# A change to a kernel

A Trainium2 kernel in raw Bass. Each change is traced through the code before it is run; then its result is given, and at the end why.

## The inputs

From the reference program:

~~~python
D_MODEL = 1024
BATCH = 1
SEQ = 512
DEPTH = 1
FOX_HEADS = 4
FOX_HEAD_DIM = D_MODEL // 16
RET_HEADS = 4
RET_HEAD_DIM = D_MODEL // 16
GDN_HEADS = 4
GDN_HEAD_DIM = D_MODEL // 8
FOX_WIDTH = FOX_HEADS * FOX_HEAD_DIM
RET_WIDTH = RET_HEADS * RET_HEAD_DIM
GDN_WIDTH = GDN_HEADS * GDN_HEAD_DIM
D_MIX = FOX_WIDTH + RET_WIDTH + GDN_WIDTH
Q_BLOCK = 128
RET_CHUNK = 128
GDN_CHUNK = 64
CONV_WIDTH = 4
RET_ANGLE_BASE = 10000.0
N_GROUPS = 4
EXPERTS_PER_GROUP = 8
TOP_K_EXPERTS = 2
EXPERT_FF = D_MODEL // 4
NORM_EPS = 1e-6
IN_SPLITS = (FOX_WIDTH, FOX_WIDTH, FOX_WIDTH, FOX_HEADS,
             RET_WIDTH, RET_WIDTH, RET_WIDTH, RET_WIDTH,
             GDN_WIDTH, GDN_WIDTH, GDN_WIDTH, GDN_WIDTH, GDN_HEADS, GDN_HEADS)
D_IN = sum(IN_SPLITS)
kernel_name = "hybrid_fox_retnet_gdn_hmoe"
F32 = jnp.float32
~~~

The reference program's inputs, by name, type and shape:

~~~text
x: float32 [1, 512, 1024]
norm1_w: float32 [1, 1024]
w_in: float32 [1, 1024, 3852]
fox_forget_bias: float32 [1, 4]
gdn_conv_w: float32 [1, 4, 1536]
gdn_a_log: float32 [1, 4]
gdn_dt_bias: float32 [1, 4]
gdn_norm_w: float32 [1, 128]
w_out: float32 [1, 1024, 1024]
norm2_w: float32 [1, 1024]
router_group_w: float32 [1, 1024, 4]
router_group_b: float32 [1, 4]
router_expert_w: float32 [1, 1024, 32]
router_expert_b: float32 [1, 4, 8]
expert_w1: float32 [1, 4, 8, 1024, 256]
expert_w3: float32 [1, 4, 8, 1024, 256]
expert_w2: float32 [1, 4, 8, 256, 1024]
final_norm_w: float32 [1024]
~~~

## The kernel

This version passes the check below. Parts that the changes do not touch are left out, as marked.

~~~python
from contextlib import ExitStack
import math
import numpy as np
import concourse.bass as bass
from concourse import mybir
F32 = mybir.dt.float32
F32R = mybir.dt.float32r
I32 = mybir.dt.int32
U32 = mybir.dt.uint32
ACT = mybir.ActivationFunctionType
ALU = mybir.AluOpType
AX_X = mybir.AxisListType.X
P = 128
D = 1024
S = 512
T = S // P
KC = D // P
HK = KC // 2
NH = 4
HD = 64
GW = NH * P
EPS = 1e-6
NG = 4
EG = 8
NE = NG * EG
FF = 256
CAP = 64
PAIRS = NE // 2
NEG = -1e30
LEVELS = 6
FQ, FK, FV, FFG = 0, 256, 512, 768
RQ, RK, RV, RG = 772, 1028, 1284, 1540
GQ, GK, GV, GZ, GA, GB = 1796, 2308, 2820, 3332, 3844, 3848
WMAX = 260
GROUPS = [("n", "zb", GZ + 260, 260), ("n", "fv", FV, 260),
# ... lines 36 to 39 left out
GIDX = {g[1]: i for i, g in enumerate(GROUPS)}
NIN = len(GROUPS)
NOUT = 4
GR_IN = 2 * NIN
GR = GR_IN + 2 * NOUT
AFTER = {g: [] for g in range(GR_IN)}
# ... lines 46 to 63 left out
FOX = [(u // T, u % T) for u in range(NH * T)]
KSTEPS = len(FOX) + 2
WS = {3 * n: n for n in range(1, T)}
OO = {3 * n + 1: n for n in range(T)}
RS = {3 * n + 2: n for n in range(NH)}
RO = {3 * n + 3: n for n in range(NH)}
MT = [2, 3, 0, 1, 4, 5, 6, 7]
PW = [S - j * P for j in range(T)]
POFF = [sum(PW[:j]) for j in range(T)]
def tensor_orders():
# ... lines 74 to 121 left out
    for n in range(NOUT):
        a += [("y", NIN + n, t) for t in range(T)]
    b += [("hT", 0), ("hT", 1), ("lgT",)] + [("hT", c) for c in range(2, KC)] + [("lg",), ("rank",)]
    return a, b
ORDER_A, ORDER_B = tensor_orders()
BANK = {}
for _base, _order in ((0, ORDER_A), (4, ORDER_B)):
    _uses, _at, _held = [0] * 4, 0, None
    for _name in _order:
        if _at % 4 == _held:
# ... lines 132 to 138 left out
CONST = {}
_at = 0
for _name, _n in [("ident", P), ("eps", 1), ("eps128", 1), ("ones", P), ("iota", CAP), ("tok1", T), ("thr", 8),
                  ("desc", NE), ("gdesc", NG), ("rankm", P), ("tri", P), ("strict", P), ("negmask", P), ("nM1", P),
                  ("cos", T * 32), ("sin", T * 32), ("nM", LEVELS * P), ("dm", NH * S)]:
    CONST[_name] = (_at, _n)
    _at += _n
NCONST = _at
NSTAY = CONST["tri"][0]
def constant_table():
    c = np.zeros((P, NCONST), np.float32)
    def put(name, v):
        a, n = CONST[name]
        c[:, a:a + n] = np.asarray(v, np.float32).reshape(P, n)
    r = np.arange(P)
    row, col = r[:, None], r[None, :]
    put("tri", row <= col)
    put("rankm", row < col)
# ... lines 157 to 167 left out
    for h in range(NH):
        rel = np.arange(S)[None, :] - row
        dm.append(np.where(rel >= 0, np.exp(np.maximum(rel, 0) * math.log1p(-(2.0 ** (-5 - h)))), 0.0) * HD ** -0.5)
    put("dm", np.stack(dm, 1))
    lin = (np.arange(HD // 2, dtype=np.float32) / np.float32(HD // 2 - 1)).astype(np.float32)
    inv = (np.float32(1.0) / np.power(np.float32(10000.0), lin).astype(np.float32)).astype(np.float32)
    pos = (np.arange(T)[None, :] * P + row).astype(np.float32)
    ang = (pos[:, :, None] * inv[None, None, :]).astype(np.float32).astype(np.float64)
    put("cos", np.cos(ang))
    put("sin", np.sin(ang))
    put("iota", np.tile(np.arange(CAP), (P, 1)))
    put("tok1", pos + 1)
    put("thr", np.tile(np.arange(8) * CAP, (P, 1)))
    put("desc", np.tile(NE - np.arange(NE), (P, 1)))
    put("gdesc", np.tile(NG - np.arange(NG), (P, 1)))
    put("eps", np.full((P, 1), EPS))
    put("eps128", np.full((P, 1), EPS * P))
    return c
def build(nc, consts, x, n1w, w_in, foxb, convw, alog, dtb, gnw, w_out, n2w, rgw, rgb, rew, reb,
          ew1, ew3, ew2, fnw, out):
    KB = 1024
    BASE = 16512
# ... lines 190 to 192 left out
    RM = R2 + 29 * KB
# ... lines 194 to 199 left out
    with ExitStack() as ctx:
        def at(name, shape, offset, dt=F32):
            return nc.alloc_sbuf_tensor_at(name, shape, dt, offset=BASE + offset)
        def sem(name):
            return ctx.enter_context(nc.semaphore(name))
        arena = ctx.enter_context(nc.sbuf_tensor("arena", [P, (229344 - BASE) // 4 - 16], F32))
        CT = at("CT", [P, NCONST], C0)
        def const(name, *dims):
            a, n = CONST[name]
            v = CT[:, a:a + n]
            return v if not dims else v.rearrange(dims[0], **dims[1])
        tri, ident, strict, negmask = const("tri"), const("ident"), const("strict"), const("negmask")
        ones, eps = const("ones"), const("eps")
        nM = const("nM", "p (l n) -> p l n", dict(l=LEVELS))
        dm = const("dm", "p (h n) -> p h n", dict(h=NH))
# ... lines 215 to 218 left out
        PDT = at("PDT", [P, 4], q0 + 32)
        PAL = at("PAL", [P, 4], q0 + 64)
        PFB = at("PFB", [P, 4], q0 + 96)
        PRB = at("PRB", [P, NG + NE], q0 + 128)
        PCW = at("PCW", [P, 4, 12], q0 + 288)
        PGN = at("PGN", [P, P], q0 + 480)
        assert q0 + 480 + 512 <= R1
        hHi = at("hHi", [P, KC, S], R1, F32R)
        hLo = at("hLo", [P, KC, S], R1 + 16 * KB, F32R)
        gsz = HK * WMAX * 4
        raw = [at(f"raw{i}", [P, HK, WMAX], R2 + i * gsz) for i in range(3)]
# ... lines 230 to 253 left out
        PT = [at(f"PT{i}", [P, T, P], R9 + (16 + 2 * i) * KB) for i in range(2)]
        small = at("small", [P, 1024], R9 + 16 * KB)
        attnT = at("attnT", [P, T, NH, P], R5)
        def pair(name, slot):
            return [at(f"{name}{i}", [P, NH, P], R4 + (slot * 2 + i) * 2 * KB) for i in range(2)]
# ... lines 259 to 276 left out
        def sml(a, n):
            return small[:, a:a + n]
        GAB = sml(0, 32).rearrange("p (t n) -> p t n", t=T)
        FFT = sml(32, 16).rearrange("p (t n) -> p t n", t=T)
# ... lines 281 to 288 left out
        pb = [ctx.enter_context(nc.psum_tensor(f"bank{i}", [P, 512], F32)) for i in range(8)]
# ... lines 290 to 313 left out
        def psum(name):
            return pb[BANK[name][0]]
        def wait_full(e, name):
            b, n = BANK[name]
            e.wait_ge(full[b], n + 1)
        def release(ins, name):
            return ins.then_inc(free[BANK[name][0]], 1)
        tcol = {"v0": 8, "v1": 10, "k0": 4, "k1": 6, "q0": 0, "q1": 2}
        CONVN = {"v0": 0, "v1": 2, "k0": 4, "k1": 6, "q0": 8, "q1": 10}
        x2 = at("x2", [P, T, D], R3)
        SLOT = [113 * KB, 65 * KB, 17 * KB]
        W13_AT = [SLOT[0], SLOT[1] + 16 * KB, SLOT[2]]
        W2_AT = [SLOT[0] + 32 * KB, SLOT[1], SLOT[2] + 32 * KB]
        x2T = at("x2T", [P, KC, S], R3 + 16 * KB)
        sqj = at("sqj", [P, 256], R3 + 32 * KB)
        h2 = at("h2", [P, T, D], R3 + 16 * KB)
        rtA = at("rtA", [P, 1024], R3 + 32 * KB)
        n2b = at("n2b", [P, D], 161 * KB)
        rtB = at("rtB", [P, 1024], R3 + 36 * KB)
        fnb = at("fnb", [P, D], SLOT[0] + 36 * KB)
        rw = at("rw", [P, KC, NG + NE], R3 + 40 * KB)
        n2p = at("n2p", [P, KC], R3 + 40 * KB + KC * (NG + NE) * 4)
        lgs = at("lgs", [P, S], R3 + 38 * KB)
        assert R3 + 40 * KB + KC * (NG + NE + 1) * 4 <= 229344 - BASE
        w13 = [at(f"w13_{i}", [P, 2, 2, KC * FF], W13_AT[i]) for i in range(3)]
        w2 = [at(f"w2_{i}", [P, 2, 2 * D], W2_AT[i]) for i in range(3)]
        xT = at("xT", [P, KC, P], 161 * KB)
        xg = [at(f"xg{i}", [P, D], R3 + (16 + 4 * i) * KB) for i in range(3)]
        oy0 = C0 + -(-NSTAY * 4 // 32) * 32
        oy = [at(f"oy{i}", [P, D], oy0 + 4 * i * KB) for i in range(3)]
        assert oy0 + 12 * KB <= q0
        sa = at("sa", [P, FF], R3 + 28 * KB)
        hid = at("hid", [P, 2, P], R3 + 29 * KB)
        hidT = at("hidT", [P, 2, P], R3 + 30 * KB)
        sel = at("sel", [P, T, 2, CAP], R3 + 36 * KB)
        selw = at("selw", [P, T, 2, CAP], R3 + 38 * KB)
        emp = at("emp", [P, 1], R3 + 31 * KB)
        dst_i = [at(f"dst{i}", [P, 1], R3 + 31 * KB + 32 * (i + 1), I32) for i in range(3)]
        tok_i = [at(f"tok{i}", [P, 1], R3 + 31 * KB + 32 * (i + 4), I32) for i in range(3)]
        dsts = at("dsts", [P, PAIRS], R3 + 31 * KB + 256, I32)
        yt = [at(f"yt{i}", [P, 2, D], SLOT[0] + 8 * KB * i) for i in range(T)]
        jk = at("jk", [P, D], SLOT[0] + 32 * KB)
        rv4 = lambda a, n, w: (rtA if n == 0 else rtB)[:, a:a + T * w].rearrange("p (t n) -> p t n", t=T)
        Wt, rank, oh1, oh2, LG = rv4(0, 0, NE), rv4(128, 0, NE), rv4(256, 0, NE), rv4(384, 0, NE), rv4(512, 0, NG + NE)
        r1 = lambda i: rtA[:, 656 + 4 * i:660 + 4 * i]
        gm, gmx, gsum, gp, m1, m2, mm1, e2, den, gate0, gate1, ss2, r2, ssf, rf = (r1(i) for i in range(15))
        ssp = rtA[:, 740:756]
        Mc = rtA[:, 760:760 + (T + 1) * NE]
        cmax = rtA[:, 720:721]
        npf = rtA[:, 721:722]
        npi = at("npi", [P, 1], R3 + 32 * KB + 4 * 736, I32)
        ml, t32, M32, ge = rv4(0, 1, NE), rv4(128, 1, NE), rv4(256, 1, NE), rv4(384, 1, NG)
        goh, gd, pen, t8 = rv4(400, 1, NG), rv4(416, 1, NG), rv4(432, 1, NG), rtB[:, 448:456]
        h2d = nc.dram_tensor("h2d", [S, D], F32, kind="Internal")
        yd = nc.dram_tensor("yd", [2 * S, D], F32, kind="Internal")
        w1v = ew1[0].rearrange("g e (p c) f -> (g e) p (c f)", c=KC)
        w3v = ew3[0].rearrange("g e (p c) f -> (g e) p (c f)", c=KC)
        w2v = ew2[0].rearrange("g e (p c) d -> (g e) p (c d)", c=2)
        outv = out[0].rearrange("(t p) d -> t p d", p=P)
        s_n2 = sem("s_n2"); s_rw = sem("s_rw"); ss2_done = sem("ss2_done"); h2_done = sem("h2_done"); s_h2d = sem("s_h2d")
        h2p_done = sem("h2p_done"); h2s_done = sem("h2s_done"); rw_ready = sem("rw_ready"); lg_used = sem("lg_used"); ssp_done = sem("ssp_done"); ssp_sum = sem("ssp_sum"); r2_done = sem("r2_done")
        rexp_in = sem("rexp_in"); rexp_done = sem("rexp_done")
        m_done = sem("m_done"); route_done = sem("route_done")
        slots_freed = sem("slots_freed")
        w13_full = [sem(f"w13_full{i}") for i in range(3)]
        w2_full = [sem(f"w2_full{i}") for i in range(3)]
        sel_ready = sem("sel_ready"); idx_full = sem("idx_full"); idx_ready = sem("idx_ready"); gathered = [sem(f"gathered{i}") for i in range(3)]
        xt_full = sem("xt_full"); xt_ready = sem("xt_ready"); up_full = sem("up_full"); sa_ready = sem("sa_ready"); loop_self = sem("loop_self"); next_rank = sem("next_rank"); pool_step = sem("pool_step")
        hid_ready = sem("hid_ready"); ht_full = sem("ht_full"); ht_ready = sem("ht_ready")
        oyA = sem("oyA"); oyB = sem("oyB"); scattered = [sem(f"scattered{i}") for i in range(3)]; s_fn = sem("s_fn")
        s_y = [sem(f"s_y{t}") for t in range(T)]
        acc_done = sem("acc_done"); ssf_done = sem("ssf_done"); fin_done = sem("fin_done")
        def turned_view(a):
            return a.rearrange("q (c p) -> q p c", c=KC)
        def plain_view(a):
            return a.rearrange("q (p c) -> q p c", c=KC)
        def passes(e, unit, start=None, stop=None):
            e.wait_ge(route_done, 1)
            n = e.value_load(npi[0:1, 0:1], min_val=1, max_val=S // CAP)
            with e.Fori(0, n) as p:
                def of(i, s):
                    n0, n12 = p * 6 + i, p * 5 + i
                    return p * PAIRS + i * 3 + s, i * 3 + s, s, n12 if s else n0, n0 + 1 if s == 2 else n12
                if start is not None:
                    start(p)
                with e.Fori(0, 4) as i:
                    for s in range(3):
                        unit(*of(i, s), True, True)
                unit(*of(4, 0), True, True)
                unit(*of(4, 1), False, True)
                unit(*of(4, 2), False, True)
                unit(*of(5, 0), False, False)
                if stop is not None:
                    stop(p)
        block = ctx.enter_context(nc.Block())
        @block.sync
        def _(sp):
            for t in range(T):
                sp.dma_start(X0[:, t, :], x[0, t * P:(t + 1) * P, :]).then_inc(s_x[t], 16)
                if t == 0:
                    sp.dma_start(CT[:, 0:NSTAY], consts[:, 0:NSTAY]).then_inc(s_const, 16)
                    sp.dma_start(n1b[:, :], n1w[0:1, :].broadcast_to([P, D])).then_inc(s_n1, 16)
            def granule(g):
                if g >= 3:
                    sp.wait_ge(wlo_done, g - 2)
                if g < GR_IN:
                    _, _, c0, w = GROUPS[g // 2]
                    src = w_in[0]
                else:
                    c0, w = 256 * ((g - GR_IN) // 2), 256
                    src = w_out[0]
                k0 = (g % 2) * HK * P
                sp.dma_start(raw[g % 3][:, :, 0:w],
                             src[k0:k0 + HK * P, c0:c0 + w].rearrange("(c p) n -> p c n", p=P)
                             ).then_inc(raw_full[g % 3], 16)
            for g in range(3):
                granule(g)
            sp.dma_start(CT[:, NSTAY:], consts[:, NSTAY:]).then_inc(s_const2, 16)
            for g in range(3, GR_IN + 4):
                granule(g)
            sp.wait_ge(mixg_done, NH)
            for t in range(T):
                sp.dma_start(x2[:, t, :], x[0, t * P:(t + 1) * P, :]).then_inc(s_x2, 16)
            sp.dma_start(n2p[:, :], n2w[0].rearrange("(c p) -> p c", p=P),
                         allow_slow_non_contiguous=True).then_inc(s_rw, 16)
            sp.dma_start(rw[:, :, 0:NG], rgw[0].rearrange("(c p) g -> p c g", p=P)).then_inc(s_rw, 16)
            sp.dma_start(rw[:, :, NG:], rew[0].rearrange("(c p) g -> p c g", p=P)).then_inc(s_rw, 16)
            def pick(q):
                return bass.ds(q * 2, 2) if not isinstance(q, int) else slice(2 * q, 2 * q + 2)
            def load_w1(q, s):
                sp.dma_start(w13[s][:, :, 0, :], w1v[pick(q)].rearrange("e p n -> p e n")).then_inc(w13_full[s], 16)
            def load_w3(q, s):
                sp.dma_start(w13[s][:, :, 1, :], w3v[pick(q)].rearrange("e p n -> p e n")).then_inc(w13_full[s], 16)
            def load_w2(q, s):
                sp.dma_start(w2[s][:, :, :], w2v[pick(q)].rearrange("e p n -> p e n")).then_inc(w2_full[s], 16)
            def load(U, q, s, behind=3):
                sp.wait_ge(up_full, U - behind + 2)
                load_w1(q, s)
                load_w3(q, s)
                sp.wait_ge(slots_freed, U + 4 - behind)
                load_w2(q, s)
            granule(GR_IN + 4)
            sp.wait_ge(slots_freed, 1)
            load_w1(0, 0)
            granule(GR_IN + 5)
            load_w3(0, 0)
            sp.dma_start(n2b[:, :], n2w[0:1, :].broadcast_to([P, D])).then_inc(s_n2, 16)
            granule(GR_IN + 6)
            load_w2(0, 0)
            granule(GR_IN + 7)
            sp.wait_ge(hlo_done, 2 * T + KC)
            load_w1(1, 1)
            load_w3(1, 1)
            sp.wait_ge(slots_freed, 3)
            load_w2(1, 1)
            load_w1(2, 2)
            for t in range(T):
                if t < T // 2:
                    sp.wait_ge(h2_done, t + 1)
                else:
                    sp.wait_ge(h2p_done, t - T // 2 + 1)
                sp.dma_start(h2d.ap()[t * P:(t + 1) * P, :], h2[:, t, :]).then_inc(s_h2d, 16)
            load_w3(2, 2)
            load_w2(2, 2)
            sp.wait_ge(route_done, 1)
            n = sp.value_load(npi[0:1, 0:1], min_val=1, max_val=S // CAP)
            with sp.Fori(0, n) as p:
                with sp.Fori(1, 5) as i:
                    for s in range(3):
                        load(p * PAIRS + i * 3 + s, i * 3 + s, s)
                load(p * PAIRS + 15, 15, 0)
                with sp.If(p + 1 < n):
                    for s in range(3):
                        load(p * PAIRS + PAIRS + s, s, s, 1 if s == 0 else 3)
            for s in range(3):
                sp.wait_ge(scattered[s], n * (96 if s == 0 else 80) + 16)
            for t in range(T):
                sp.dma_start(yt[t][:, :, :], yd.ap().rearrange("(k t p) d -> t p k d", k=2, p=P)[t]).then_inc(s_y[t], 16)
                if t == 0:
                    sp.dma_start(fnb[:, :], fnw.rearrange("(a d) -> a d", a=1).broadcast_to([P, D])).then_inc(s_fn, 16)
            for t in range(T):
                sp.wait_ge(fin_done, t + 1)
                sp.dma_start(outv[t], x2[:, t, :]).then_inc(s_out, 16)
            sp.wait_ge(s_out, 16 * T)
        @block.tensor
        def _(pe):
            order = {0: list(ORDER_A), 1: list(ORDER_B)}
            def begin(name):
                b, n = BANK[name]
                assert order[b // 4].pop(0) == name, name
                if n:
                    pe.wait_ge(free[b], n)
                return pb[b]
            def end(ins, name):
                ins.then_inc(full[BANK[name][0]], 1)
            def granule(g):
                pe.wait_ge(wlo_done, g + 1)
                half = g % 2
                n = g // 2
                hi, lo = whi[g % 2], wlo[g % 2]
                kind, w = ("n", 256) if g >= GR_IN else (GROUPS[n][0], GROUPS[n][3])
                for b in range(T if kind == "n" else 2):
# ... lines 516 to 519 left out
                    for c in range(HK):
# ... lines 521 to 531 left out
                        for i, (l, r) in enumerate(terms):
                            m = pe.matmul(o, l, r, start=(kc == 0 and i == 0), stop=(kc == KC - 1 and i == 2),
                                          skip_group_check=True)
                    if half == 1:
# ... lines 536 to 544 left out
            def four(name, f):
                ps = begin(name)
                for h in range(NH):
                    o = ps[:, h * P:(h + 1) * P]
                    m = f(h, o)
                end(m, name)
            def mm(o, l, r):
                return pe.matmul(o, l, r, start=True, stop=True)
# ... lines 553 to 703 left out
            for c in MT:
# ... lines 705 to 710 left out
                four(("mT", c), lambda t, o: pe.transpose(o, mix[:, t, c * P:(c + 1) * P], ident))
            pe.wait_ge(hlo_done, 2 * T + KC)
            def turn_x2(n):
                for c in (2 * n, 2 * n + 1):
                    pe.wait_ge(x2_done, T * (n + 1))
                    four(("hT", c), lambda t, o: pe.transpose(o, x2[:, t, c * P:(c + 1) * P], ident))
            def logits(n):
                ps = begin(("lgT",)) if n == 0 else psum(("lgT",))
                if n == 0:
                    pe.wait_ge(rw_ready, 1)
                for c in (2 * n, 2 * n + 1):
                    b, used = BANK[("hT", c)]
                    pe.wait_ge(free[b], used + 1)
                    m = pe.matmul(ps[0:NG + NE, :], rw[:, c, :], x2T[:, c, :], start=(c == 0), stop=(c == KC - 1),
                                  skip_group_check=True)
                if n < NOUT - 1:
                    m.then_inc(lg_used, 1)
                else:
                    end(m, ("lgT",))
# ... lines 730 to 752 left out
            def indices(U):
                pe.wait_ge(sel_ready, U + 1)
                pe.wait_ge(idx_ready, U + 1)
                for t in range(T):
                    m = pe.matmul(pb[0][:, 0:1], selw[:, t, :, :], ones[:, 0:1], start=(t == 0), stop=(t == T - 1))
                m.then_inc(idx_full, 1)
            def turn(U, s, use):
                pe.wait_ge(gathered[s], use * 16 + 16)
                pe.wait_ge(xt_ready, U + 1)
                for c in range(KC):
                    m = pe.transpose(pb[1 + c // 4][:, (c % 4) * P:(c % 4 + 1) * P], xg[s][:, c * P:(c + 1) * P], ident)
                m.then_inc(xt_full, 1)
            def start(p):
                indices(p * PAIRS)
                indices(p * PAIRS + 1)
                turn(p * PAIRS, 0, p * 6)
                indices(p * PAIRS + 2)
            def unit(U, q, s, use, nuse, ahead, more):
                if ahead:
                    indices(U + 3)
                pe.wait_ge(xt_ready, U + 2)
                pe.wait_ge(w13_full[s], use * 32 + 32)
                pe.wait_ge(hid_ready, U + 1)
                for c in range(KC):
                    for e in range(2):
                        r = slice(e * CAP, (e + 1) * CAP)
                        m = pe.matmul(pb[3][r, :], xT[:, c, r], w13[s][:, e, :, c * FF:(c + 1) * FF],
                                      start=(c == 0), stop=(c == KC - 1), skip_group_check=True)
                m.then_inc(up_full, 1)
                if more:
                    turn(U + 1, (s + 1) % 3, nuse)
                pe.wait_ge(hid_ready, U + 2)
                pe.wait_ge(ht_ready, U + 1)
                for c in range(2):
                    m = pe.transpose(pb[4][:, c * P:(c + 1) * P], hid[:, c, :], ident)
                m.then_inc(ht_full, 1)
                pe.wait_ge(ht_ready, U + 2)
                pe.wait_ge(w2_full[s], use * 16 + 16)
                pe.wait_ge(oyA, U + 1)
                pe.wait_ge(oyB, U + 1)
                for n in range(2):
                    for c in range(2):
                        for e in range(2):
                            r = slice(e * CAP, (e + 1) * CAP)
                            m = pe.matmul(pb[5 + n][r, :], hidT[:, c, r],
                                          w2[s][:, e, c * D + n * 512:c * D + (n + 1) * 512],
                                          start=(c == 0), stop=(c == 1), skip_group_check=True)
                m.then_inc(slots_freed, 1)
            passes(pe, unit, start)
        def weight_high(e, g):
            w = 256 if g >= GR_IN else GROUPS[g // 2][3]
            e.wait_ge(raw_full[g % 3], 16 * (g // 3 + 1))
            if g >= 2:
                e.wait_ge(gran_used, g - 1)
            e.activation(whi[g % 2][:, :, 0:w], raw[g % 3][:, :, 0:w], ACT.Copy).then_inc(whi_done, 1)
        @block.scalar
        def _(act):
            cnt = [0]
            def link(ins):
                cnt[0] += 1
                ins.then_inc(act_self, 1)
                act.wait_ge(act_self, cnt[0])
            act.dma_start(PW48[:, :], convw[0].rearrange("k (b p) -> (k b) p", p=P)).then_inc(s_cw, 16)
            for dst, src in ((PDT[:, :], dtb[0:1, :].broadcast_to([P, 4])),
                             (PAL[:, :], alog[0:1, :].broadcast_to([P, 4])),
                             (PFB[:, :], foxb[0:1, :].broadcast_to([P, 4])),
# ... lines 819 to 823 left out
            for t in range(T):
                act.wait_ge(s_x[t], 16)
                link(act.activation(junk[:, :], X0[:, t, :], ACT.Square, accum_out=ssx[:, t:t + 1]))
                act.activation(ssx[:, t:t + 1], ssx[:, t:t + 1], ACT.Sqrt, scale=1.0 / D, bias=eps).then_inc(ssx_done, 1)
            weight_high(act, 0)
            weight_high(act, 1)
# ... lines 830 to 837 left out
            def evac(n):
                kind, what, _, w = GROUPS[n]
                if kind == "n":
# ... lines 841 to 858 left out
                    act.wait_ge(free[BANK[name][0]], BANK[name][1] + 1)
                    act.sem_inc(y_copied, 1) if what not in ("zb", "za", "rg") else act.sem_inc(z_in, 1)
                elif what in ("fq", "fk"):
                    for b in range(2):
# ... lines 863 to 867 left out
                else:
                    for b in range(2):
# ... lines 870 to 883 left out
                        else:
                            dst = (kT if what[0] == "k" else qT)[:, h, :]
                        act.activation(dst, cacc[i % 2][:, :], ACT.Silu).then_inc(silu_done, 1)
            def task(k):
                if k[0] == "evac":
# ... lines 889 to 906 left out
                elif k[0] == "ss" and k[1] == 1:
                    act.wait_ge(ss_read, 2)
                    act.activation(rks, ssk, ACT.Sqrt, bias=eps)
                    act.activation(rqs[:, :], ssq, ACT.Sqrt, scale=float(P), bias=const("eps128")).then_inc(root_done, 1)
                elif k[0] == "prep":
# ... lines 912 to 946 left out
            act.wait_ge(z_in, 3)
            act.activation(mix[:, :, 256:D], mix[:, :, 256:D], ACT.Silu).then_inc(silu2_done, 1)
            for i in range(4):
                name = ("rT", i)
# ... lines 951 to 955 left out
            for k in range(KSTEPS):
# ... lines 957 to 992 left out
                if k == 16:
                    act.wait_ge(ssr_done, 2)
                    act.activation(ssx4, ssx4, ACT.Sqrt, scale=1.0 / HD, bias=eps).then_inc(rtr_done, 1)
                    act.activation(ssn, ssn, ACT.Sqrt, scale=1.0 / P, bias=eps).then_inc(rtr_done, 1)
            for c in MT:
                name = ("mT", c)
                wait_full(act, name)
                act.activation(hHi[:, c, :], psum(name)[:, :], ACT.Copy).then_inc(hhi_done, 1)
            def squares_and_columns(n):
                for t in range(T):
                    act.wait_ge(x2_done, T * n + t + 1)
                    link(act.activation(sqj[:, :], x2[:, t, n * 256:(n + 1) * 256], ACT.Square,
                                        accum_out=ssp[:, 4 * t + n:4 * t + n + 1]))
                if n == NOUT - 1:
                    act.sem_inc(ssp_done, 1)
                for c in (2 * n, 2 * n + 1):
                    name = ("hT", c)
                    wait_full(act, name)
                    release(act.activation(x2T[:, c, :], psum(name)[:, :], ACT.Copy), name)
            for j in range(2 * NOUT):
                if j + 2 < 2 * NOUT:
                    weight_high(act, GR_IN + j + 2)
                if j and j % 2 == 0:
                    squares_and_columns(j // 2 - 1)
            squares_and_columns(NOUT - 1)
            act.wait_ge(ssp_sum, 1)
            act.activation(ss2, ss2, ACT.Sqrt, scale=1.0 / D, bias=eps).then_inc(ss2_done, 1)
            name = ("lgT",)
            wait_full(act, name)
            release(act.activation(lgs[0:NG + NE, :], psum(name)[0:NG + NE, :], ACT.Copy), name)
            act.wait_ge(r2_done, 1)
            for t in range(T // 2, T):
                act.activation(turned_view(h2[:, t, :]), plain_view(x2[:, t, :]), ACT.Copy,
                               scale=r2[:, t:t + 1]).then_inc(h2s_done, 1)
            act.wait_ge(rexp_in, 1)
            act.activation(gd, gd, ACT.Exp).then_inc(rexp_done, 1)
            act.wait_ge(rexp_in, 2)
            act.activation(e2, mm1, ACT.Exp).then_inc(rexp_done, 1)
            def turned(U):
                act.wait_ge(xt_full, U + 2)
                act.wait_ge(up_full, U + 1)
                act.activation(xT[:, 0:4, :], pb[1][:, :].rearrange("p (c n) -> p c n", n=P), ACT.Copy)
                act.activation(xT[:, 4:8, :], pb[2][:, :].rearrange("p (c n) -> p c n", n=P), ACT.Copy).then_inc(xt_ready, 1)
            def unit(U, q, s, use, nuse, ahead, more):
                act.wait_ge(up_full, U + 2)
                act.activation(sa[:, :], pb[3][:, 0:FF], ACT.Silu).then_inc(sa_ready, 1)
                if more:
                    turned(U + 1)
                act.wait_ge(ht_full, U + 2)
                act.activation(hidT[:, :, :], pb[4][:, 0:2 * P].rearrange("p (c n) -> p c n", n=P), ACT.Copy).then_inc(ht_ready, 1)
                act.wait_ge(slots_freed, U + 4)
                act.wait_ge(scattered[s], use * 16 + 16)
                act.activation(oy[s][:, 512:D], pb[6][:, :], ACT.Copy).then_inc(oyB, 1)
            passes(act, unit, lambda p: turned(p * PAIRS))
            for t in range(T):
                act.wait_ge(acc_done, t + 1)
                act.activation(jk[:, :], yt[t][:, 0, :], ACT.Square, accum_out=ssf[:, t:t + 1]).then_inc(ssf_done, 1)
                act.wait_ge(ssf_done, 2 * t + 1)
                act.activation(ssf[:, t:t + 1], ssf[:, t:t + 1], ACT.Sqrt, scale=1.0 / D, bias=eps).then_inc(ssf_done, 1)
        @block.gpsimd
        def _(pool):
            cnt = [0]
            def link(ins):
                cnt[0] += 1
                ins.then_inc(pool_self, 1)
                pool.wait_ge(pool_self, cnt[0])
            def weight_low(g):
                w = 256 if g >= GR_IN else GROUPS[g // 2][3]
                pool.wait_ge(whi_done, g + 1)
                pool.tensor_tensor(wlo[g % 2][:, :, 0:w], raw[g % 3][:, :, 0:w], whi[g % 2][:, :, 0:w].bitcast(F32),
                                   ALU.subtract).then_inc(wlo_done, 1)
            def bc(m):
                return m.unsqueeze(1).broadcast_to([P, NH, P])
            weight_low(0)
            weight_low(1)
            def squares(k):
                for h in range(NH):
                    n = NH * k + h
                    pool.wait_ge(silu_done, NH + n + 1)
                    if k:
                        wait_full(pool, ("ss", 0))
                    src = (kT if k == 0 else qT)[:, h, :]
                    pool.tensor_tensor(nrm[n % 4][:, :], src, src, ALU.mult).then_inc(sq_done, 1)
# ... lines 1076 to 1093 left out
                    rotary(rk, 2)
            def rotary(r, n):
                pool.wait_ge(y_copied, n + 1)
                v = r[:, :, :].rearrange("p t (h s n) -> p t h s n", h=NH, s=2)
                t1, t2 = v[:, :, :, 0, :], v[:, :, :, 1, :]
                co = cosT.unsqueeze(2).broadcast_to([P, T, NH, 32])
                si = sinT.unsqueeze(2).broadcast_to([P, T, NH, 32])
                if n == 2:
                    pool.wait_ge(rot_done, 1)
                pool.tensor_tensor(rtmp[0][:, :, :, :], t1, co, ALU.mult)
                pool.tensor_tensor(rtmp[1][:, :, :, :], t2, si, ALU.mult)
                pool.tensor_tensor(rtmp[2][:, :, :, :], t1, si, ALU.mult)
                link(pool.tensor_tensor(rtmp[3][:, :, :, :], t2, co, ALU.mult))
                pool.tensor_tensor(t1, rtmp[0][:, :, :, :], rtmp[1][:, :, :, :], ALU.subtract)
                pool.tensor_tensor(t2, rtmp[2][:, :, :, :], rtmp[3][:, :, :, :], ALU.add).then_inc(rot_done, 1)
            for g in range(GR_IN):
                weight_low(g + 2)
                for k in AFTER[g]:
                    task(k)
            pool.wait_ge(silu2_done, 1)
            for t in range(T):
                m4 = mix[:, t, GW:D].rearrange("p (h n) -> p h n", h=NH)
                j = pool.tensor_tensor(m4, m4, bc(PGN[:, :]), ALU.mult)
            j.then_inc(zg_done, 1)
            for t in range(T):
                pool.wait_ge(og_done, t + 1)
                pool.tensor_tensor(gsq[t][:, :, :], kbg[:, t, :, :], kbg[:, t, :, :], ALU.mult).then_inc(sqr_done, 1)
            pool.wait_ge(oret_done, NH)
            pool.tensor_tensor(osq[:, :, :], oret[:, :, :], oret[:, :, :], ALU.mult).then_inc(sqr_done, 1)
            for g in range(GR_IN, GR - 2):
                weight_low(g + 2)
                if g == GR_IN + 2:
                    pool.wait_ge(s_rw, 48)
                    pool.tensor_tensor(rw[:, :, :], rw[:, :, :], n2p[:, :].unsqueeze(2).broadcast_to([P, KC, NG + NE]),
                                       ALU.mult).then_inc(rw_ready, 1)
            pool.wait_ge(s_n2, 16)
            for t in range(T // 2, T):
                pool.wait_ge(h2s_done, t - T // 2 + 1)
                pool.tensor_tensor(turned_view(h2[:, t, :]), turned_view(h2[:, t, :]), plain_view(n2b[:, :]),
                                   ALU.mult).then_inc(h2p_done, 1)
            pool.wait_ge(s_h2d, 16 * T)
            def gather(U, s, turned):
                pool.wait_ge(idx_ready, U + 2)
                pool.wait_ge(xt_full, turned + 1)
                pool.sem_inc(pool_step, 1)
                pool.indirect_dma_start(xg[s][:, :], None, h2d.ap()[:, :],
                                        bass.IndirectOffsetOnAxis(ap=tok_i[s][:, 0:1].bitcast(U32), axis=0),
                                        bounds_check=S - 1, oob_is_err=False).then_inc(gathered[s], 16)
            def unit(U, q, s, use, nuse, ahead, more):
                if ahead:
                    gather(U + 3, s, U + 1)
                pool.wait_ge(oyA, U + 2)
                pool.wait_ge(oyB, U + 2)
                pool.sem_inc(pool_step, 1)
                pool.indirect_dma_start(yd.ap()[:, :],
                                        bass.IndirectOffsetOnAxis(ap=dst_i[s][:, 0:1].bitcast(U32), axis=0),
                                        oy[s][:, :], None, bounds_check=2 * S - 1, oob_is_err=False).then_inc(scattered[s], 16)
            pool.wait_ge(route_done, 1)
            for k in range(3):
                pool.dma_start(oy[k][:, 0:KC], fnw.rearrange("(p c) -> p c", c=KC)).then_inc(scattered[k], 16)
            def start(p):
                for k in range(3):
                    gather(p * PAIRS + k, k, p * PAIRS)
            passes(pool, unit, start)
        @block.vector
        def _(dve):
            cnt = [0]
            def link(ins):
                cnt[0] += 1
                ins.then_inc(dve_self, 1)
                dve.wait_ge(dve_self, cnt[0])
            def v4(name):
                return psum(name)[:, :].rearrange("p (h n) -> p h n", h=NH)
            dve.wait_ge(s_n1, 16)
            for t in range(T):
                dve.wait_ge(ssx_done, t + 1)
                link(dve.reciprocal(rx[:, t:t + 1], ssx[:, t:t + 1]))
                dve.scalar_tensor_tensor(out=X0[:, t, :], in0=X0[:, t, :], scalar=rx[:, t:t + 1], in1=n1b[:, :],
                                         op0=ALU.mult, op1=ALU.mult).then_inc(xn_done, 1)
            for t in range(T):
                for i in range(2):
                    name = ("xT", t, i)
                    dve.wait_ge(hhi_done, 2 * t + i + 1)
                    tk = slice(t * P, (t + 1) * P)
                    cs = slice(4 * i, 4 * i + 4)
                    j = dve.tensor_tensor(hLo[:, cs, tk], psum(name)[:, :].rearrange("p (c n) -> p c n", n=P),
                                          hHi[:, cs, tk].bitcast(F32), ALU.subtract)
                    release(j, name)
                    dve.wait_ge(free[BANK[name][0]], BANK[name][1] + 1)
                    dve.sem_inc(hlo_done, 1)
            def evac(n):
                kind, what, _, _ = GROUPS[n]
                if what not in CONVN:
                    return
                for b in range(2):
# ... lines 1189 to 1202 left out
            def gates():
                dve.wait_ge(y_copied, 1)
                dve.wait_ge(z_in, 1)
                dve.wait_ge(s_par, 16 * 6)
                dtv = PDT[:, :].unsqueeze(1).broadcast_to([P, T, 4])
                fbv = PFB[:, :].unsqueeze(1).broadcast_to([P, T, 4])
                dve.tensor_tensor(z8[:, :, 0:4], GAB[:, :, 0:4], dtv, ALU.add)
                link(dve.tensor_tensor(hv[:, :, 4:8], FFT, fbv, ALU.add))
                link(dve.tensor_scalar(z8[:, :, 4:8], hv[:, :, 4:8], -1.0, None, ALU.mult))
                dve.scalar_tensor_tensor(out=az, in0=z8, scalar=-1.0, in1=z8, op0=ALU.mult, op1=ALU.max).then_inc(gexp_in, 1)
                dve.wait_ge(gexp_done, 1)
                link(dve.tensor_scalar(dd, e8, 2.0, None, ALU.add))
                link(dve.reciprocal(sv, dd))
                link(dve.tensor_tensor(sv, sv, e8, ALU.mult))
                link(dve.tensor_tensor(qv, sv, sv, ALU.mult))
                link(dve.tensor_scalar(hv, qv, 1.0 / 17, None, ALU.mult))
                for c in (15, 13, 11, 9, 7, 5, 3):
                    link(dve.scalar_tensor_tensor(out=hv, in0=hv, scalar=1.0 / c, in1=qv, op0=ALU.add, op1=ALU.mult))
                link(dve.scalar_tensor_tensor(out=hv, in0=hv, scalar=1.0, in1=sv, op0=ALU.add, op1=ALU.mult))
                link(dve.tensor_scalar(sp8, z8, 0.0, None, ALU.max))
                link(dve.scalar_tensor_tensor(out=sp8, in0=hv, scalar=2.0, in1=sp8, op0=ALU.mult, op1=ALU.add))
                link(dve.tensor_scalar(eb, eb, 1.0, None, ALU.add))
                dve.reciprocal(beta, eb)
                t3 = lambda a: a.rearrange("p (t n) -> p t n", t=T)
                link(dve.tensor_tensor(t3(gg), sp8[:, :, 0:4], ea.unsqueeze(1).broadcast_to([P, T, 4]), ALU.mult))
                dve.tensor_scalar(t3(lf), sp8[:, :, 4:8], -1.0, None, ALU.mult)
                dve.tensor_scalar(gg, gg, -1.0, None, ALU.mult).then_inc(gates_done, 1)
            def task(k):
                if k[0] == "evac":
# ... lines 1232 to 1234 left out
                elif k[0] == "gcum":
                    wait_full(dve, k)
                    dve.tensor_copy(cum, psum(k)[:, 0:48]).then_inc(cum_done, 1)
                    dve.wait_ge(cum_done, 1)
                    dve.tensor_scalar(c8, cum[:, 32:48], -float(HD ** 0.5), None, ALU.mult).then_inc(cum_done, 1)
                    release(dve.tensor_tensor(tl, cum[:, 16:32], cum[:, 0:16], ALU.subtract), k)
                    dve.wait_ge(free[BANK[k][0]], BANK[k][1] + 1)
# ... lines 1242 to 1310 left out
                    def update(name, dst, in1, op, s):
                        wait_full(dve, name)
                        release(dve.tensor_tensor(dst, v4(name), in1, op), name)
                        b, n = BANK[name]
                        dve.wait_ge(free[b], n + 1)
                        dve.sem_inc(s, 1)
# ... lines 1317 to 1328 left out
            for k in range(KSTEPS):
                if k < 16:
# ... lines 1331 to 1343 left out
                    dve.wait_ge(free[BANK[name][0]], BANK[name][1] + 1)
                    dve.tensor_scalar(nmx[:, k:k + 1], mx[:, k:k + 1], -float(HD ** -0.5), None, ALU.mult).then_inc(sx_ready, 1)
                if k in WS:
                    n = WS[k]
# ... lines 1348 to 1388 left out
                if k >= 2:
# ... lines 1390 to 1393 left out
                    link(dve.reciprocal(ri[:, u:u + 1], rs[:, u:u + 1]))
                    j = dve.tensor_scalar(mix[:, t, h * HD:(h + 1) * HD], psum(name)[:, 0:HD], ri[:, u:u + 1], None, ALU.mult)
                    release(j, name)
                    dve.wait_ge(free[BANK[name][0]], BANK[name][1] + 1)
# ... lines 1398 to 1432 left out
            dve.sem_inc(slots_freed, 2)
            dve.wait_ge(ssp_done, 1)
            dve.tensor_reduce(ss2, ssp.rearrange("p (t n) -> p t n", t=T), AX_X, ALU.add).then_inc(ssp_sum, 1)
            dve.wait_ge(ss2_done, 1)
            dve.reciprocal(r2, ss2).then_inc(r2_done, 1)
            dve.wait_ge(r2_done, 1)
            dve.wait_ge(s_n2, 16)
            dve.wait_ge(lg_used, T // 2)
            for t in range(T // 2):
                dve.scalar_tensor_tensor(out=turned_view(h2[:, t, :]), in0=plain_view(x2[:, t, :]), scalar=r2[:, t:t + 1],
# ... lines 1443 to 1449 left out
            def top(src, desc, mx_, one, scratch, n):
                b = lambda a: a.unsqueeze(2).broadcast_to([P, T, n])
                link(dve.tensor_reduce(mx_, src, AX_X, ALU.max))
                link(dve.tensor_tensor(scratch, src, b(mx_), ALU.is_equal))
                link(dve.tensor_tensor(scratch, scratch, desc.unsqueeze(1).broadcast_to([P, T, n]), ALU.mult))
                link(dve.tensor_reduce(gmx, scratch, AX_X, ALU.max))
                link(dve.tensor_tensor(one, scratch, b(gmx), ALU.is_equal))
# ... lines 1457 to 1485 left out
            dve.wait_ge(rexp_done, 2)
            link(dve.tensor_scalar(den, e2, 1.0, None, ALU.add))
            link(dve.reciprocal(den, den))
            link(dve.tensor_tensor(gate0, gp, den, ALU.mult))
# ... lines 1490 to 1493 left out
            link(dve.tensor_reduce(cmax, psum(name)[:, T * NE:(T + 1) * NE], AX_X, ALU.max))
            link(dve.tensor_scalar(t8, const("thr"), cmax, None, ALU.is_lt))
            link(dve.tensor_reduce(npf, t8, AX_X, ALU.add))
            for one_ahead in (idx_full, idx_ready, xt_full, xt_ready, up_full, hid_ready, ht_full, ht_ready, oyA, oyB):
                dve.sem_inc(one_ahead, 1)
            dve.tensor_copy(npi[:, :], npf).then_inc(route_done, 1)
            def entries(U, q, s, turned):
                dve.wait_ge(idx_full, U + 1)
                ev = lambda a: a[:, :, bass.ds(q * 2, 2)] if not isinstance(q, int) else a[:, :, 2 * q:2 * q + 2]
                b = lambda a: ev(a).unsqueeze(3).broadcast_to([P, T, 2, CAP])
                it = const("iota").unsqueeze(1).broadcast_to([P, 2 * T, CAP]).rearrange("p (t e) n -> p t e n", t=T)
# ... lines 1505 to 1510 left out
                dve.wait_ge(xt_full, turned + 1)
                dve.tensor_scalar(tok_i[s][:, :], col(dsts, q), (S - 1) | (4 * S), None, ALU.bitwise_and).then_inc(idx_ready, 1)
            def link2(ins, n):
                ins.then_inc(loop_self, 1)
                dve.wait_ge(loop_self, n)
            def col(a, q):
                return a[:, bass.ds(q, 1)] if not isinstance(q, int) else a[:, q:q + 1]
            def unit(U, q, s, use, nuse, ahead, more):
                if ahead:
                    entries(U + 3, q + 3, s, U + 1)
                dve.wait_ge(sa_ready, U + 1)
                dve.wait_ge(ht_full, U + 1)
                v = lambda a: a.rearrange("q (p c) -> q p c", c=2)
                dve.tensor_tensor(hid[:, :, :].rearrange("q c p -> q p c"), v(sa[:, :]), v(pb[3][:, FF:2 * FF]),
                                  ALU.mult).then_inc(hid_ready, 1)
                dve.wait_ge(slots_freed, U + 4)
                dve.wait_ge(scattered[s], use * 16 + 16)
                dve.tensor_copy(dst_i[s][:, :], col(dsts, q))
                dve.tensor_copy(oy[s][:, 0:512], pb[5][:, :]).then_inc(oyA, 1)
            def stop(p):
                dve.tensor_scalar(rank, rank, -float(CAP), None, ALU.add).then_inc(next_rank, 1)
                dve.wait_ge(next_rank, p + 1)
            dve.wait_ge(s_h2d, 16 * T)
            def start(p):
                for k in range(3):
                    entries(p * PAIRS + k, k, k, p * PAIRS)
            passes(dve, unit, start, stop)
            def final_norm(t):
                dve.wait_ge(ssf_done, 2 * t + 2)
                link(dve.reciprocal(rf[:, t:t + 1], ssf[:, t:t + 1]))
                dve.scalar_tensor_tensor(out=x2[:, t, :], in0=yt[t][:, 0, :], scalar=rf[:, t:t + 1], in1=fnb[:, :],
                                         op0=ALU.mult, op1=ALU.mult).then_inc(fin_done, 1)
# ... lines 1543 to 1553 left out
_INS = ["x", "norm1_w", "w_in", "fox_forget_bias", "gdn_conv_w", "gdn_a_log", "gdn_dt_bias", "gdn_norm_w", "w_out",
        "norm2_w", "router_group_w", "router_group_b", "router_expert_w", "router_expert_b",
        "expert_w1", "expert_w3", "expert_w2", "final_norm_w"]
_OUTS = [((1, S, D), "float32")]
def kernel(**inputs):
# ... lines 1559 to 1565 left out
    args = [nc.dram_tensor("const_dram", table.shape, _mybir.dt.from_np(table.dtype), kind="ExternalInput").ap()]
    for name in _INS:
        a = _np.ascontiguousarray(inputs[name])
        arrays[f"in_{name}_dram"] = a
        args.append(nc.dram_tensor(f"in_{name}_dram", a.shape, _mybir.dt.from_np(a.dtype), kind="ExternalInput").ap())
    for i, (shape, dtype) in enumerate(_OUTS):
        dt = _mybir.dt.from_np(_np.dtype(dtype))
        args.append(nc.dram_tensor(f"out_{i}_dram", shape, dt, kind="ExternalOutput").ap())
# ... lines 1574 to 1577 left out
~~~

## The check

Each version is built for the chip and then run in the instruction-level simulator with its race detector on. The run must end, and the outputs must be finite and agree with the reference within bounds. A version can fail by a data race, a semaphore race, a deadlock, NaN or inf, wrong values, a read of memory that it has not written, or a refusal by the build. The simulator fills memory that was never written with NaN and refuses most reads of bytes that still belong to an earlier tile.

## Change 1, to the kernel above

~~~diff
--- before.py
+++ after.py
@@ -371,7 +371,7 @@
         w2v = ew2[0].rearrange("g e (p c) d -> (g e) p (c d)", c=2)
         outv = out[0].rearrange("(t p) d -> t p d", p=P)
         s_n2 = sem("s_n2"); s_rw = sem("s_rw"); ss2_done = sem("ss2_done"); h2_done = sem("h2_done"); s_h2d = sem("s_h2d")
-        h2p_done = sem("h2p_done"); h2s_done = sem("h2s_done"); rw_ready = sem("rw_ready"); lg_used = sem("lg_used"); ssp_done = sem("ssp_done"); ssp_sum = sem("ssp_sum"); r2_done = sem("r2_done")
+        h2p_done = sem("h2p_done"); pass_done = sem("pass_done"); h2s_done = sem("h2s_done"); rw_ready = sem("rw_ready"); lg_used = sem("lg_used"); ssp_done = sem("ssp_done"); ssp_sum = sem("ssp_sum"); r2_done = sem("r2_done")
         rexp_in = sem("rexp_in"); rexp_done = sem("rexp_done")
         m_done = sem("m_done"); route_done = sem("route_done")
         slots_freed = sem("slots_freed")
@@ -387,15 +387,14 @@
             return a.rearrange("q (c p) -> q p c", c=KC)
         def plain_view(a):
             return a.rearrange("q (p c) -> q p c", c=KC)
-        def passes(e, unit, start=None, stop=None):
+        def passes(e, unit, start, stop=None):
             e.wait_ge(route_done, 1)
+            start(0)
             n = e.value_load(npi[0:1, 0:1], min_val=1, max_val=S // CAP)
             with e.Fori(0, n) as p:
                 def of(i, s):
                     n0, n12 = p * 6 + i, p * 5 + i
                     return p * PAIRS + i * 3 + s, i * 3 + s, s, n12 if s else n0, n0 + 1 if s == 2 else n12
-                if start is not None:
-                    start(p)
                 with e.Fori(0, 4) as i:
                     for s in range(3):
                         unit(*of(i, s), True, True)
@@ -405,6 +404,9 @@
                 unit(*of(5, 0), False, False)
                 if stop is not None:
                     stop(p)
+                e.sem_inc(pass_done, 1)
+                with e.If(p + 1 < n):
+                    start(p + 1)
         block = ctx.enter_context(nc.Block())
         @block.sync
         def _(sp):
@@ -474,6 +476,7 @@
                     sp.wait_ge(h2p_done, t - T // 2 + 1)
                 sp.dma_start(h2d.ap()[t * P:(t + 1) * P, :], h2[:, t, :]).then_inc(s_h2d, 16)
             load_w3(2, 2)
+            sp.wait_ge(gathered[0], 16)
             load_w2(2, 2)
             sp.wait_ge(route_done, 1)
             n = sp.value_load(npi[0:1, 0:1], min_val=1, max_val=S // CAP)
@@ -1028,6 +1031,7 @@
             act.activation(gd, gd, ACT.Exp).then_inc(rexp_done, 1)
             act.wait_ge(rexp_in, 2)
             act.activation(e2, mm1, ACT.Exp).then_inc(rexp_done, 1)
+            act.activation(sqj[0:1, 0:1], eps[0:1, :], ACT.Silu)
             def turned(U):
                 act.wait_ge(xt_full, U + 2)
                 act.wait_ge(up_full, U + 1)
@@ -1126,6 +1130,8 @@
                     pool.wait_ge(s_rw, 48)
                     pool.tensor_tensor(rw[:, :, :], rw[:, :, :], n2p[:, :].unsqueeze(2).broadcast_to([P, KC, NG + NE]),
                                        ALU.mult).then_inc(rw_ready, 1)
+            for k in range(3):
+                pool.dma_start(oy[k][:, 0:KC], fnw.rearrange("(p c) -> p c", c=KC)).then_inc(scattered[k], 16)
             pool.wait_ge(s_n2, 16)
             for t in range(T // 2, T):
                 pool.wait_ge(h2s_done, t - T // 2 + 1)
@@ -1148,9 +1154,6 @@
                 pool.indirect_dma_start(yd.ap()[:, :],
                                         bass.IndirectOffsetOnAxis(ap=dst_i[s][:, 0:1].bitcast(U32), axis=0),
                                         oy[s][:, :], None, bounds_check=2 * S - 1, oob_is_err=False).then_inc(scattered[s], 16)
-            pool.wait_ge(route_done, 1)
-            for k in range(3):
-                pool.dma_start(oy[k][:, 0:KC], fnw.rearrange("(p c) -> p c", c=KC)).then_inc(scattered[k], 16)
             def start(p):
                 for k in range(3):
                     gather(p * PAIRS + k, k, p * PAIRS)
~~~

### Trace

1. The hunks in order.
 - A semaphore `pass_done` is added.
 - `passes` now calls `start(0)` after the `route_done` wait and before `value_load`. The call at the top of each trip is gone.
 - At the end of a trip comes `e.sem_inc(pass_done, 1)`, then `start(p + 1)` under `If(p + 1 < n)`.
 - SP waits for `gathered[0]` at 16 before `load_w2(2, 2)`.
 - ACT gains a Silu from `eps[0:1, :]` into `sqj[0:1, 0:1]` after the two router Exps.
 - Pool's three fills of `oy[k][:, 0:KC]`, which raise `scattered[k]`, move ahead of `wait_ge(s_n2, 16)`. Their `route_done` wait is removed.

2. Order of passes. Old trip p: start(p), units, stop(p). New: start(0), then units, stop(p), start(p+1). With n=1 the calls are start(0), units 0 to 15, stop(0). With n=2 they are start(0), units, stop(0), start(1), units, stop(1). At the last trip the If is false. Each engine's sequence is the same as before. All four callers (PE, ACT, Pool, DVE) supply a `start`. With the integer 0, `gather(0 + k, k, 0)`, `entries(k, k, k, 0)` and `turned(0)` get plain integers. For trip 1, `(p+1)*PAIRS` = 16 and `(p+1)*6` = 6, which match the old values.

3. Does `value_load` still see a valid `npi` after start(0)? It sits at R3 + 32 KB + 2944 bytes. The starts write `sel`/`selw` (R3 + 36 to 40 KB), `dsts`/`tok_i` (R3 + 31 KB), `xg` (R3 + 16 to 28 KB) and `xT`. None reaches it. `tensor_copy(npi...)` carries `route_done`, on which every engine has waited.

4. `pass_done` is raised by four engines, and no printed line waits for it. An increment without a waiter cannot satisfy a wrong wait.

5. SP's new wait: can it close a cycle? `gather(0, 0, 0)` needs `idx_ready` 2 (one preset, one from entries(0)), `xt_full` 1 (preset) and `s_h2d` 64. SP issues all four h2d stores before the new wait. `entries(0)` needs `idx_full` 1, preset, and PE's indices(0) needs `sel_ready` and `idx_ready` 1. None of these needs w2[2] or any later SP command. `route_done` comes from DVE, through `rexp_done` and `ss2_done`, with no later SP work in the chain. The wait ends. Could another increment fill the 16? The next gather on slot 0 is U=3, behind `xt_full` 2, raised by `turn(0, 0, 0)` after `gathered[0]` reached 16. That closes it.

6. The moved fills. `oy0` starts at the constants past NSTAY: tri, strict, negmask and nM1 take 2 KB, cos and sin 1 KB, nM 3 KB, dm 8 KB. So oy0 lands in tri, oy1 (at 4 KB) in nM, and oy2 (at 8 KB) in dm. Are those dead by then? Pool has passed `oret_done` at NH, all `og_done` values, and `weight_low(GR - 1)`, which waits for `whi_done` GR. ACT's `weight_high(GR - 1)` waits for `gran_used` GR-2, so PE is well inside the w_out granules, after the mixing matmuls and the mT transposes. The names used in routing (rankm, ones, iota, tok1, thr, desc, gdesc, ident, eps) lie below NSTAY. SP's constant load at NSTAY was consumed in the mixing phase. The exact readers are partly left out, but nothing printed after this point reads an overwritten constant. The lost `route_done` wait is still made inside `passes`, before any gather or scatter.

7. `scattered[k]` is at 16 after each fill, now earlier. The first `scattered[s] >= 16` waits still need that fill. The first scatter on slot `s` needs `oyA` s + 2, which DVE raises only after this wait. The totals SP waits for, n*96+16 and n*80+16, are unchanged.

8. The new ACT instruction. Operands: one fp32 element from `eps`, one written at `sqj[0, 0]`, both SBUF on partition 0. This is legal. Which bytes are they? `sqj = at("sqj", [P, 256], R3 + 32 * KB)` and `rtA = at("rtA", [P, 1024], R3 + 32 * KB)` start at the same offset. Byte 0 of partition 0 is `rtA[0, 0]`, and `Wt` is `rv4(0, 0, NE)` = rtA[:, 0:128]. So the store hits `Wt[0, t=0, e=0]`.

9. Who else touches that word in this phase? The older sqj stores were all in `squares_and_columns`, before `ssp_done`, and DVE's routing starts after that. The new store sits after `act.activation(e2, mm1, ACT.Exp).then_inc(rexp_done, 1)`. DVE waits for `rexp_done` 2, which e2 itself raises, so the wait does not cover the Silu behind it. DVE then runs den, gate0, four hidden lines, the counting and `route_done`, then `entries(0)`. There `ev(a)` takes columns 0:2 of a [P, T, NE] table and broadcasts it to [P, T, 2, CAP], the shape needed to build `sel` and `selw` from `rank` and `Wt`. The bodies using Wt are left out, but it is a routing table in the NE layout with no printed reader or writer outside this phase.

10. Is there any edge from the Silu to DVE before that? It has no `then_inc`. ACT's next increment is `xt_ready` in `turned(0)`, which waits for `xt_full` 2, from PE's turn(0), which needs gather 0, which needs `idx_ready` 2 from DVE's entries(0). So DVE finishes entries(0), including its access to Wt columns 0 and 1, before any ACT signal could cover the Silu. `s_h2d` 64 depends only on ACT work (`h2s_done`) before the Silu. The reverse edge is missing too: ACT's last wait, `rexp_in` 2, precedes any DVE access after `rexp_done` 2. Write against read in entries(0) is unordered, and write against write also if Wt is filled after the exponentials.

11. Values. Silu(1e-6) is about 5e-7. It matters only if token 0 uses expert 0, or not at all if DVE overwrites it later. A wrong result is possible, but the missing order holds on every schedule.

12. Weighing: the pass reshuffle, the SP wait and the early fills hold together. The warm-up Silu writes into live routing storage through the alias sqj/rtA, with no semaphore either way. The forecast is a data race between ACT's store and DVE's accesses to Wt, met before any wrong value would be. The reserve is that the Wt lines are not visible.

Verdict before the run: it fails with a data race (chance of passing: 9 in 100).

### Result

The version failed with a data race.

~~~text
RaceCondition: Single-core race (core 0)
WRITE(rtA_128) without proper synchronization with prior op WRITE(sqj_126) which is Activation instruction #264, but this WRITE is only synchronized with Activation instructions through #259.
Prior Instruction I-4444 : ACT Activation out=[dt.float32@sqj_126_set:[[256, 1], [1, 1]]] in=[dt.float32@CT_49_set+128:[[4082, 1], [1, 1]], 0, 1, 0] func=ActivationFunctionType.Silu 
Current Instruction I-6030 : DVE TensorScalarPtr wait:S[dve_self]>=95 out=[dt.float32@rtA_128_set:[[1024, 128], [1, 128]]] in=[dt.float32@rtA_128_set+384:[[1024, 128], [1, 128]], 512, dt.float32@rtB_130_set+128:[[1024, 128], [1, 128]]] op0=AluOpType.mult reverse0=False op1=AluOpType.add reverse1=False apply_transpose=False is_tensor_scalar_addr=False is_scalar_tensor_tensor=True is_tensor_tensor_scan=False negate_second_output=False 
~~~

## Trying a fix

Steps 8 to 10 found it: Activation #264 is the Silu into `sqj[0:1, 0:1]`; DVE's write of `rtA[:, 0:128]`, which is `Wt`, is covered only through #259. The Silu needs a scratch word outside DVE's routing; `ssf[0:1, 0:1]` next belongs to ACT's final Square.

~~~diff
--- before.py
+++ after.py
@@ -1032,5 +1032,5 @@
             act.wait_ge(rexp_in, 2)
             act.activation(e2, mm1, ACT.Exp).then_inc(rexp_done, 1)
-            act.activation(sqj[0:1, 0:1], eps[0:1, :], ACT.Silu)
+            act.activation(ssf[0:1, 0:1], eps[0:1, :], ACT.Silu)
             def turned(U):
                 act.wait_ge(xt_full, U + 2)
~~~

`ssf` is `rtA[:, 708:712]`, apart from the tables, `cmax`, `npf`, `npi` and `ssp`. Its next printed writer is ACT's `accum_out=ssf[:, t:t + 1]`, many semaphore exchanges later; DVE reads it only after `ssf_done`. No count or space changes. What remains is a hidden use of that word, or a fault in the reshuffled passes or the early `oy` fills that the race hid; both look unlikely. Chance of passing: 88 in 100.

The patched version passed the check.

The run confirms that the race is gone; the patched version was not run on a chip. The patch cures the fault by moving the dummy store to a word that ACT itself writes next in the printed lines; it adds no order and keeps the Silu in its place. The try's guess that no left-out line uses that word drew no complaint. The reshuffled passes, SP's wait and the early fills passed together, not each alone.

## Why change 1 failed

Where one of two engines writes bytes that the other reads or writes, semaphores must order the two accesses; the Trainium skill's architecture page calls unsynchronized access to the same memory a real hazard. Before the change, ACT's last stores through `sqj` ended before `ssp_done`, for which DVE waits.

On a chip a late Silu would replace a routing word; a table load before it, if the compiler places one there, would make it later.

The trace in hindsight. The forecast was right, by the right cause. Steps 8 to 10 decided it: the shared offset, the touched word of `Wt`, and the Silu with no increment.

Step 9 rested on the left-out bodies that use `Wt`, and step 10 built the pair around the read in `entries(0)`, keeping write against write open. The message reports write against write; whether the later read also races is not shown. That write likely stands before `dve.wait_ge(rexp_done, 2)`, in a left-out line: the wait would cover `e2`, the Exp in front of the Silu, and the message gives cover only through #259. Step 10 tied write against write to a fill after the exponentials, which is narrower than that.

The patched version keeps the reshaped `passes`, SP's wait on `gathered[0]` and the early `oy` fills, which passed together in the simulator. Whether a second pass ran there is not shown.

To carry over. When a warm-up or dummy instruction is given a scratch destination, look up every tensor whose bytes overlap it, check that each read or write of those bytes before or after the new store, by another engine, a DMA or the same engine, is ordered with it, and check that no value still needed there is overwritten.
